# A change to a kernel

A Trainium2 kernel in Tile. Each change is traced through the code before it is run; then its result is given, and at the end why.

## The inputs

From the reference program:

~~~python
D_MODEL = 1024
BATCH = 1
SEQ = 256
DEPTH = 2
CHUNK = 64
Q_BLOCK = 128
HEAD_DIM = 64
N_HEADS_FOX = 6
N_HEADS_SB = 5
N_HEADS_DSA = 5
W_FOX = N_HEADS_FOX * HEAD_DIM
W_SB = N_HEADS_SB * HEAD_DIM
W_DSA = N_HEADS_DSA * HEAD_DIM
KV_LATENT = 128
N_IDX_HEADS = 4
IDX_DIM = 64
TOPK_MAX = 256
ROPE_THETA = 500000.0
ROPE_DIM = HEAD_DIM // 4
D_FF = 2816
N_BRANCH = 3
EPS = 1e-6
D_IN = 3 * W_FOX + N_HEADS_FOX + 3 * W_SB + W_DSA + KV_LATENT + N_IDX_HEADS * IDX_DIM + IDX_DIM + N_IDX_HEADS + N_BRANCH * D_MODEL
SWA_Q_HEADS = 8
SWA_KV_HEADS = 2
SWA_WINDOW = 128
MOBA_HEADS = 8
MOBA_BLOCK = 256
MOBA_TOPK = 3
MOBA_Q_CHUNK = 32
D_FF_2 = 4 * D_MODEL
ROPE_THETA_2 = 10000.0
NORM_EPS = 1e-6
NEG_INF = -1e30
SWA_Q_W = SWA_Q_HEADS * HEAD_DIM
SWA_KV_W = SWA_KV_HEADS * HEAD_DIM
MOBA_W = MOBA_HEADS * HEAD_DIM
IN_SPLITS = [SWA_Q_W, SWA_KV_W, SWA_KV_W, MOBA_W, MOBA_W, MOBA_W, D_MODEL, D_MODEL]
IN_W = int(sum(IN_SPLITS))
_drawn_inputs = setup_inputs
def setup_inputs(seed=0):
    out = dict(first_inputs(seed))
    for name, value in second_inputs(seed + 1).items():
        if name != "x":
            out[name + "_2"] = value
    return out
def setup_inputs(seed=0):
    import zlib
    import numpy as np
    out = dict(_drawn_inputs(seed))
    spreads = {}
    factors = {'g_kv_latent': 7.096,
     'g_idx_k': 3.031,
     'g_ffn2': 4.048,
     'g_final': 2.805,
     'rms_mix_2': 8.0,
     'q_norm_swa_2': 8.0,
     'k_norm_swa_2': 8.0,
     'q_norm_moba_2': 8.0,
     'k_norm_moba_2': 8.0,
     'swa_sinks_2': 8.0}
    for name, (base, spread) in spreads.items():
        noise = np.random.default_rng([zlib.crc32(name.encode()), seed]).standard_normal(out[name].shape)
        drawn = base * np.exp(spread * noise) if base else spread * noise
        out[name] = __import__('jax').numpy.asarray(drawn.astype(out[name].dtype))
    for name, factor in factors.items():
        out[name] = (out[name] * factor).astype(out[name].dtype)
    return out
~~~

## The kernel

This version passes the check below. Parts that the changes do not touch are left out, as marked.

~~~python
from contextlib import ExitStack
import concourse.bass as bass
import concourse.tile as tile
from concourse import mybir
from concourse._compat import with_exitstack
F32 = mybir.dt.float32
F32R = mybir.dt.float32r
BF16 = mybir.dt.bfloat16
I32 = mybir.dt.int32
AF = mybir.ActivationFunctionType
ALU = mybir.AluOpType
AX = mybir.AxisListType
PSUM = bass.MemoryType.PSUM
D = 1024
DFF = 2816
EPS = 1e-6
NEG = -1e30
BLOCKED = -3.0e38
TAKEN = -3.4e38
MAGIC = 12582912.0
NBUF = 8
NRAW = 4
NS4 = 14
NS2 = 17
LEAD = 6
SKEW_2 = 7
SKEW_1 = 6
JOB_GAP = 2
PREP_WAIT = 5
SEL_WAIT = 2
FIRST_GATES = 3
TAIL_SKEW = 3
LAST_CUTS = (0, 512, 768, 1024)
CHORE_PACE = (2, 3)
UP_WAIT = 2
ACT_WAIT = 3
P_WAIT = 4
BLOCK_WAITS = (2, 4, 4)
MERGE_WAIT = 3
PT_WAIT = 3
ROPE_WAIT = 5
PI = 3.1415925
TWO_PI = (6.28125, 0.0019350051879882812, 3.0199159819567e-07)
COLS = {}
_n = 0
for _l in range(2):
    for _k in ("g_ffn1", "g_mix", "g_ffn2"):
        COLS[_k, _l] = _n
        _n += 8
    COLS["g_kv_latent", _l] = _n
    _n += 1
COLS["c_2"] = _n
_n += 8
COLS["is_scale"] = _n
_n += 1
NCOLS = _n
@with_exitstack
def tile_kernel(ctx: ExitStack, tc: tile.TileContext, a, out, stages=99):
    nc = tc.nc
    V, S, T, G = nc.vector, nc.scalar, nc.tensor, nc.gpsimd
    def pool(name, bufs, **kw):
        return ctx.enter_context(tc.tile_pool(name=name, bufs=bufs, **kw))
    const = pool("const", 1)
    rawp = pool("rawp", NRAW)
    hip = pool("hip", NBUF)
    lop = pool("lop", NBUF)
    s4p = pool("s4p", NS4)
    s2p = pool("s2p", NS2)
    small = pool("small", 6)
    mmp = pool("mmp", 3, space=PSUM)
    trp = pool("trp", 5, space=PSUM)
    dram = pool("dram", 1, space=bass.MemoryType.DRAM)
    blocksp = pool("blocksp", 4, space=bass.MemoryType.DRAM)
    backp = pool("backp", 1)
    ctx.enter_context(tc.manual_schedule())
    def slab4(shape, dt=F32):
        return s4p.tile(shape, dt, name="s4", tag="s4")
    def slab2(shape, dt=F32):
        return s2p.tile(shape, dt, name="s2", tag="s2")
    def bank():
        return trp.tile([128, 512], F32, name="tr")
    def row(name, l, n):
        ap = a[name]
        return bass.AP(tensor=ap.tensor, offset=ap.offset + l * ap.shape[-1], ap=[[0, 128], [1, n]])
    def bc(ap, shape):
        return ap.to_broadcast(shape)
    def tk(t):
        return slice(t * 128, (t + 1) * 128)
    x = [const.tile([128, D], F32, name=f"x{t}") for t in range(2)]
    ident = const.tile([128, 128], F32, name="ident")
    cols = const.tile([128, NCOLS], F32, name="cols")
    tri = const.tile([128, 256], F32, name="tri")
    nhalf = const.tile([128, 32], F32, name="nhalf")
    identb = const.tile([128, 128], BF16, name="identb")
    masks = const.tile([128, 5, 128], BF16, name="masks")
    trir = const.tile([128, 2, 128], F32R, name="trir")
    rope1 = const.tile([128, 2, 2, 16], F32, name="rope1")
    sin2 = const.tile([128, 2, 2, 32], F32, name="sin2")
    mods = [dram.tile([12, 512], F32, name=f"mods{l}") for l in range(2)]
    modd = [dram.tile([12, 512], F32, name=f"modd{l}") for l in range(2)]
    one = const.tile([128, 32], F32, name="one")
    csil = const.tile([128, 8], F32, name="csil")
    rowb = const.tile([128, 2, 96], F32, name="rowb")
    ZERO, CAUSAL, PREV, STRICT_T = 0, 1, 2, 4
    def gcol(name, l):
        c = COLS[name, l]
        return cols[:, c:c + 8]
    def setup_late():
# ... lines 109 to 116 left out
        for dst, src in ((tri, a["tri"][:, 0:256]), (late, a["tri"][:, 256:512].rearrange("p (a b) -> p a b", a=2)), (mk, a["masks"]), (rope1, a["rope1"]), (pi, a["pos"]), (inv, bc(a["inv"][None, :], [128, 32]))):
            nc.sync.dma_start(out=dst, in_=src)
            yield 2
        for l in range(2):
            for c, n, nm in ((0, 6, "b_forget"), (8, 8, "swa_sinks_2"), (32, 64, "g_idx_k")):
                nc.sync.dma_start(out=rowb[:, l, c:c + n], in_=row(nm, l, n))
                yield 2
        yield 8
# ... lines 125 to 135 left out
        for t in range(2):
            V.tensor_scalar(ang[:, t], inv, pf[:, t:t + 1], None, op0=ALU.mult)
        for first in (True, False):
            V.tensor_scalar(n, ang, 0.15915494309189535, MAGIC, op0=ALU.mult, op1=ALU.add)
            V.tensor_scalar(n, n, -MAGIC, None, op0=ALU.add)
# ... lines 141 to 152 left out
        V.tensor_scalar(nh, nh, PI, -PI, op0=ALU.min, op1=ALU.max)
        V.tensor_scalar(ang, ang, PI, -PI, op0=ALU.min, op1=ALU.max)
        S.activation(sin2[:, :, 0], nh, AF.Sin)
        S.activation(sin2[:, :, 1], ang, AF.Sin)
        spawn(launcher())
    chains = []
    jobs = []
    def spawn(gen):
        chains.append([0, gen])
    def step():
        for c in list(chains):
            if c[0] > 1:
                c[0] -= 1
                continue
            try:
                c[0] = next(c[1]) or 1
            except StopIteration:
                chains.remove(c)
    def launcher():
        while True:
            kind = next((k for k in jobs if k[0]()), None)
            while kind is not None and kind[2]:
                spawn(kind[2].pop(0)())
                yield kind[1]
            if kind is not None:
                jobs.remove(kind)
            yield 1
    def transposes(src, n=128):
        pt = trp.tile([128, 4, 128], F32, name="tr")
        for i, s in enumerate(src):
            T.transpose(pt[:n, i, :], s, ident)
        return pt
    def chunks(src, k):
        return [src[:, i * 128:(i + 1) * 128] for i in range(k)]
    class HT:
        def __init__(self, sizes=None):
            self.q, self.done, self.blocks = {}, set(), {}
            self.at = [(i, j) for i, n in enumerate(sizes or [4] * 8) for j in range(n)]
        def tile(self, i):
            if i not in self.q:
                self.q[i] = (slab4([128, 4, 256], F32R), slab4([128, 4, 256], F32R))
            return self.q[i]
        def put(self, i, t, src, n=4):
            h, l = self.tile(i)
            S.activation(h[:, :n, tk(t)], src, AF.Copy)
            yield 1
            V.tensor_sub(l[:, :n, tk(t)], src, h[:, :n, tk(t)].bitcast(F32))
            self.done.add((i, t))
        def put_blocks(self, i, t, src):
            turned = slab2([128, 512])
            V.transpose(turned, src.rearrange("p (c j a) -> p j c a", j=4, a=32))
            if t == 0:
                self.blocks[i] = blocksp.tile([128, 4, 2, 128], F32, name="d")
            d = self.blocks[i]
            yield BLOCK_WAITS[0]
            nc.scalar.dma_start(out=d[:, :, t], in_=turned.rearrange("p (j e) -> p j e", j=4))
            if t == 0:
                return
            yield BLOCK_WAITS[1]
            back = backp.tile([128, 4, 2, 128], F32, name="back")
            for j in range(4):
                nc.scalar.dma_start(out=back[32 * j:32 * j + 32], in_=self.blocks[i].rearrange("(i a) j t e -> j a i (t e)", a=32)[j])
            yield BLOCK_WAITS[2]
            h, l = self.tile(i)
            for u in range(2):
                x_, hu, lu = back[:, :, u].rearrange("p i (c s) -> p c i s", s=32), *(z[:, :, tk(u)].rearrange("p c (i s) -> p c i s", s=32) for z in (h, l))
                S.activation(hu, x_, AF.Copy)
                yield 1
                V.tensor_sub(lu, x_, hu.bitcast(F32))
                self.done.add((i, u))
        def ready(self, kc, t):
            return (self.at[kc][0], t) in self.done
        def get(self, kc, t, p):
            i, j = self.at[kc]
            h, l = self.q[i]
            return h[:p, j, tk(t)], l[:p, j, tk(t)]
    class Block:
        def __init__(self, ap, K, n0, n, h, after, skew=0, second=None):
            self.ap, self.K, self.n0, self.n, self.h, self.after, self.skew = ap, K, n0, n, h, after, skew
            self.ps = {}
            self.cols = [(n0, 0, n)] if second is None else [(n0, 0, n // 2), (second, n // 2, n // 2)]
            self.rows = [min(128, K - k) for k in range(0, K, 128)]
    plan = []
    class Prep:
        def __init__(self, kind, A=None, sh=None, gB=None):
            self.kind, self.A, self.sh, self.gB = kind, A, sh, gB
            self.y = {}
            self.hT = HT()
            w = const.tile([128, 2, 8], F32, name=f"prep{len(preps)}")
            preps.append(self)
            self.ms = w
            self.r = [w[:, t, 4:5] for t in range(2)]
        def square(self, t, nh, o=0):
            S.activation(slab2([128, 512], BF16), x[t][:, nh * 512:(nh + 1) * 512], AF.Square, scale=1.0 / 32,
                         accum_out=self.ms[:, t, o + nh:o + nh + 1])
        def rsqrt(self, t):
            ms = self.ms[:, t]
            V.tensor_scalar(ms[:, 0:1], ms[:, 0:1], ms[:, 1:2], EPS, op0=ALU.add, op1=ALU.add)
            G.tensor_tensor(self.r[t], ms[:, 0:1], nhalf[:, 0:1], op=ALU.pow)
        def half(self, t, nh):
            xs = x[t][:, nh * 512:(nh + 1) * 512]
            ms = self.ms[:, t]
            self.square(t, nh)
            if self.kind == 1:
                if nh == 1:
                    self.rsqrt(t)
                yield 2 if nh else 6
                yield from self.put(t, nh, xs)
                return
            if self.kind == "final":
# ... lines 263 to 269 left out
            if self.kind == "final":
# ... lines 271 to 274 left out
                rr = ms[:, 5:6]
            else:
                self.rsqrt(t)
            zs = []
# ... lines 279 to 282 left out
            yield PREP_WAIT
            pts = [transposes(chunks(z, 4)) for z in zs]
            for i in range(2):
                for _ in self.hT.put(i, t, pts[i]):
                    pass
            if self.kind == "final":
                for i in range(2):
                    xs = x[t][:, i * 512:(i + 1) * 512]
                    V.tensor_scalar(xs, xs, self.r[t], None, op0=ALU.mult)
        def put(self, t, nh, src):
            pt = transposes(chunks(src, 4))
            yield 1
            tmp = slab2([128, 4, 128])
            V.tensor_tensor(tmp, pt, bc(self.A[:, nh * 4:nh * 4 + 4, None], [128, 4, 128]), op=ALU.mult)
            yield from self.hT.put(nh, t, tmp)
    preps = []
    def chores():
        nxt = None
        for l in range(2):
            w = a["w_ada_2"][l].rearrange("(p k) n -> p k n", k=8)
            for s in range(12):
                for k in range(8):
                    raw, nxt = nxt, (slab2([128, 512]), k, l, s)
                    nc.sync.dma_start(out=nxt[0], in_=w[:, k, s * 512:(s + 1) * 512])
                    yield CHORE_PACE[k % len(CHORE_PACE)]
                    while busy:
                        yield 1
                    if raw is not None:
                        accumulate(*raw)
        yield 2
        accumulate(*nxt)
    accs = []
    def accumulate(raw, k, l, s):
        c = csil[:, k:k + 1]
        if k == 0:
            accs.append(slab2([128, 512]))
            V.tensor_scalar(accs[0], raw, c, None, op0=ALU.mult)
        else:
            V.scalar_tensor_tensor(accs[0], raw, c, accs[0], op0=ALU.mult, op1=ALU.add)
        if k == 7:
            spawn(reduce_slice(l, s, accs.pop()))
    def reduce_slice(l, s, acc):
        held.append(acc)
        if s % 3 < 2:
            return
        yield 3
        while busy:
            yield 1
        ps = bank()
        for i in range(3):
            T.matmul(ps[32 * i:32 * i + 32], one, held[i], start=True, stop=True)
        held.clear()
        yield 1
        m = slab2([128, 512])
        S.activation(m[0:96], ps[0:96], AF.Copy)
        nc.sync.dma_start(out=mods[l][s - 2:s + 1], in_=m[0:96:32])
        if s < 11:
            return
        m, b, g = (slab2([12, 512]) for _ in range(3))
        V.memset(g, 1.0)
        nc.sync.dma_start(out=b, in_=a["b_ada_2"][l].rearrange("(s n) -> s n", n=512))
        for v, nm in ((1, "rms_mix_2"), (4, "rms_mlp_2")):
            nc.sync.dma_start(out=g[v * 2:v * 2 + 2], in_=a[nm][l].rearrange("(s n) -> s n", n=512))
        yield 3
        nc.sync.dma_start(out=m, in_=mods[l])
        yield 6
        V.tensor_add(m, m, b)
        V.scalar_tensor_tensor(m, m, cols[:12, COLS["is_scale"]:COLS["is_scale"] + 1], g, op0=ALU.add, op1=ALU.mult)
        nc.sync.dma_start(out=modd[l], in_=m)
        mod_done.add(l)
    held = []
    mod_done = set()
    busy = []
    def mod_row(dst, l, v):
        assert l in mod_done
        for h in range(2):
            g = slab2([128, 512])
            nc.sync.dma_start(out=g, in_=modd[l][v * 2 + h:v * 2 + h + 1, :].to_broadcast([128, 512]))
            dst.append(g)
    def plan_ffn(l, prep, w_gu, w_down, nxt, before_down=None):
        sizes = [4, 4, 4, 4, 4, 2]
        aT = HT(sizes)
        for j in range(6):
            n, c0 = sizes[j] * 128, sum(sizes[:j]) * 128
            sg = {}
            def silu(t, ps, n=n, sg=sg):
                sg[t] = slab2([128, 512])
                S.activation(sg[t][:, :n], ps[:, :n], AF.Silu, scale=prep.r[t])
                yield
            def mul(t, ps, n=n, sg=sg, j=j):
                act = slab2([128, 512])
                V.scalar_tensor_tensor(act[:, :n], ps[:, :n], prep.r[t], sg.pop(t)[:, :n], op0=ALU.mult, op1=ALU.mult)
                if n == 512:
                    yield 1
                    yield from aT.put_blocks(j, t, act)
                    return
                yield ACT_WAIT
                pt = transposes(chunks(act, n // 128))
                yield 1
                yield from aT.put(j, t, pt[:, :n // 128], n // 128)
            def both(t, ps, silu=silu, mul=mul):
                yield from silu(t, ps[:, 0:256])
                yield from mul(t, ps[:, 256:512])
            if n == 256:
                plan.append(Block(w_gu[l], D, c0, 512, prep.hT, both, second=DFF + c0))
            else:
                plan.append(Block(w_gu[l], D, c0, n, prep.hT, silu, skew=SKEW_1 * (j == 0)))
                plan.append(Block(w_gu[l], D, DFF + c0, n, prep.hT, mul))
        if before_down:
            before_down()
        for nh in range(2):
            def add(t, ps, nh=nh):
                xs = x[t][:, nh * 512:(nh + 1) * 512]
                V.scalar_tensor_tensor(xs, ps, 0.5, xs, op0=ALU.mult, op1=ALU.add)
                yield from nxt.half(t, nh)
            if nh and nxt.kind == "final":
                plan.append(lambda: busy.append(1))
            plan.append(Block(w_down[l], DFF, nh * 512, 512, aT, add))
    TS = ((0, 128), (128, 256))
    PLAIN = masks[:, CAUSAL], masks[:, ZERO:CAUSAL + 1].rearrange("p a b -> p (a b)")
    WINDOW = masks[:, CAUSAL], masks[:, PREV:PREV + 2].rearrange("p a b -> p (a b)")
    def softmax_heads(qk, mask, scales, deliver, sinks=None):
# ... lines 405 to 410 left out
        for i, sp in enumerate(sps):
            st = small.tile([128, 8], F32, name="st")
            mx, ngm = st[:, 0:2], st[:, 2:4]
            P = slab2([128, 384])
# ... lines 415 to 417 left out
            for t in range(2):
                sc = scales[i](t)[1]
                if sinks is None:
                    V.tensor_scalar(ngm[:, t:t + 1], mx[:, t:t + 1], sc, None, op0=ALU.mult)
                else:
                    V.tensor_scalar(ngm[:, t:t + 1], mx[:, t:t + 1], sc, sinks[i][1], op0=ALU.mult, op1=ALU.min)
            sts.append(st)
# ... lines 425 to 440 left out
                V.tensor_scalar(P[:, c0:c0 + w], P[:, c0:c0 + w], mx[:, t:t + 1], None, op0=ALU.mult)
        yield P_WAIT
        pts = [transposes(chunks(P, 3)) for P in Ps]
        yield 1
        PTs = []
        for pt in pts:
            PT = slab2([128, 384])
            S.activation(PT, pt[:, 0:3].rearrange("p a b -> p (a b)"), AF.Copy)
            PTs.append(PT)
        yield PT_WAIT
        for i, PT in enumerate(PTs):
            yield from deliver(i)(PT)
    EIGHTH = lambda t: (0.125, -0.125)
    def halves(n):
        return [slice(64 * e, 64 * e + 64) for e in range(n)]
    class Pairs(HT):
        def __init__(self, heads):
            super().__init__()
            self.n, self.held, self.got = heads, [], 0
        def ready(self, kc, t):
            return self.got == self.n
        def put_head(self, h, PT, v0, v1):
            self.held.append((PT, v0, v1))
            if h % 2 == 0 and h < self.n - 1:
                return
            held, self.held = self.held, []
            ps = bank()
            halves = [(ps[o:o + 64], *e) for o, e in zip((0, 64), held)]
            for p, PT, v0, v1 in halves:
                T.matmul(p[:, 0:256], v0, PT[:, 0:256], start=True, stop=False)
            for p, PT, v0, v1 in halves:
                T.matmul(p[:, 128:256], v1, PT[:, 256:384], start=False, stop=True)
            n = 64 * len(held)
            hi, lo = self.tile(0)
            yield 1
            S.activation(hi[:n, h // 2], ps[:n, 0:256], AF.Copy)
            yield 1
            V.tensor_sub(lo[:n, h // 2], ps[:n, 0:256], hi[:n, h // 2].bitcast(F32))
            self.got += len(held)
    def plan_mixer(l, prep, nxt):
        w = a["w_in"][l]
        hT, r = prep.hT, prep.r
        F = {}
        flags = set()
        def rope(v, t, heads):
            s = slab2([128, 2, 6, 16])
            z = v[:, :, 0:16]
            for cs in range(2):
                V.tensor_tensor(s[:, cs, :heads], z, bc(rope1[:, t, cs, None, :], [128, heads, 16]), op=ALU.mult)
            V.tensor_sub(v[:, :, 0:8], s[:, 0, :heads, 0:8], s[:, 1, :heads, 8:16])
            V.tensor_add(v[:, :, 8:16], s[:, 0, :heads, 8:16], s[:, 1, :heads, 0:8])
        def idx(t, ps):
            if t == 0:
                F["iT"] = slab4([128, 4, 256])
                F["wi"] = const.tile([128, 2, 8], F32, name=f"wi{l}")
                F["wkv"] = slab2([128, 128])
                nc.sync.dma_start(out=F["wkv"], in_=a["w_kv_up"][l])
            wi = F["wi"][:, t]
            iT = F["iT"]
            I = slab2([128, 512])
            S.activation(I[:, 0:448], ps[:, 0:448], AF.Copy, scale=r[t])
            S.activation(wi[:, 0:4], ps[:, 448:452], AF.Copy, scale=r[t])
            yield 1
            if t == 0:
                for u in range(2):
                    V.tensor_scalar(r8[u], r[u], 0.125, None, op0=ALU.mult)
            jk = slab2([128, 128])
            ms = wi[:, 4:6]
            V.scalar_tensor_tensor(jk, I[:, 0:128], 1.0 / 128, I[:, 0:128], op0=ALU.mult, op1=ALU.mult, accum_out=ms[:, 0:1])
# ... lines 510 to 516 left out
            yield 2
            pt = transposes(chunks(I, 4))
            yield 1
            c = COLS["g_kv_latent", l]
# ... lines 521 to 525 left out
        def index_scores():
# ... lines 527 to 530 left out
            for i in range(6):
                if i in (0, 2):
                    sps[i], sps[i + 1] = bank(), bank()
                    for t, (c0, wd) in enumerate(TS):
                        for e, rows in enumerate(halves(2)):
                            T.matmul(sps[i + e][:, c0:c0 + wd], iT[rows, i // 2, tk(t)], iT[rows, 2, 0:wd], start=True, stop=True)
                if 1 <= i < 5:
                    rls[i - 1] = slab2([128, 384])
                    S.activation(rls[i - 1], sps.pop(i - 1)[:, 0:384], AF.Relu)
                if i >= 2:
                    rl = rls.pop(i - 2)
                    for t, (c0, wd) in enumerate(TS):
                        A, c = acc[:, c0:c0 + wd], F["wi"][:, t, i - 2:i - 1]
                        if i == 2:
                            V.tensor_scalar(A, rl[:, c0:c0 + wd], c, None, op0=ALU.mult)
                        else:
                            V.scalar_tensor_tensor(A, rl[:, c0:c0 + wd], c, A, op0=ALU.mult, op1=ALU.add)
                yield 1
            for t, (c0, wd) in enumerate(TS):
                V.memset(acc[0:64, c0 + wd - 64:c0 + wd], BLOCKED)
            for _ in range(8):
                for t, (c0, wd) in enumerate(TS):
                    m8 = small.tile([128, 8], F32, name="m8")
# ... lines 554 to 561 left out
        def qc(t, ps):
            Q = slab2([128, 512])
            S.activation(Q[:, 0:320], ps[:, 0:320], AF.Copy, scale=r[t])
            while ("idx", t) not in flags:
                yield 1
            if t == 0:
# ... lines 568 to 579 left out
            yield 2
            pt = transposes(chunks(Q, 4))
            yield 1
            S.activation(F["qcT"][:, :, tk(t)], pt, AF.Copy)
            flags.add(("qc", t))
        def dsa_pair(h0):
            sel, vc, qcT = F["sel"], F["vc"], F["qcT"]
            return softmax_heads([(qcT[o, h0 // 2], qcT[o, 3]) for o in halves(min(2, 5 - h0))], (sel[:, 0:128], sel[:, 128:384]),
                                 (EIGHTH, EIGHTH), lambda i: lambda PT: yc.put_head(h0 + i, PT, vc[:, 0], vc[:, 1]))
        yb = Pairs(5)
        r8 = [prep.ms[:, t, 6:7] for t in range(2)]
        def sb_side(name, scale):
            def f(t, ps):
                if t == 0:
                    F[name] = slab4([128, 4, 256])
                z = slab2([128, 320])
                S.activation(z, ps[:, :320], AF.Copy, scale=scale[t])
                yield 3
                pt = transposes(chunks(z, 2))
                T.transpose(pt[:64, 2], z[:, 256:320], ident)
                yield 1
                S.activation(F[name][:, 0:2, tk(t)], pt[:, 0:2], AF.Copy)
                S.activation(F[name][:64, 2, tk(t)], pt[:64, 2], AF.Copy)
                flags.add((name, t))
            return f
        def value(name, n):
            def f(t, ps):
                F[name, t] = slab2([128, 512])
                S.activation(F[name, t][:, :n], ps[:, :n], AF.Copy, scale=r[t])
                flags.add((name, t))
                yield
            return f
        def sb_pair(h0):
# ... lines 613 to 615 left out
            for z, (q_, k_) in zip(zs, qk):
                T.matmul(z[:, 0:256], k_[:, 0:128], q_[:, 0:256], start=True, stop=False)
            for z, (q_, k_) in zip(zs, qk):
                T.matmul(z[:, 256:384], k_[:, 128:256], q_[:, 128:256], start=False, stop=False)
            for z in zs:
                T.matmul(z.rearrange("p (a b) -> p a b", a=2)[:, :, 0:128], identb, bc(masks[:, STRICT_T, None, :], [128, 2, 128]),
                         start=False, stop=True)
            yield 1
            es, parts_ = [], []
# ... lines 625 to 631 left out
            for z, e in zip(zs, es):
                hi, lo = slab2([128, 384], F32R), slab2([128, 384], F32R)
                V.scalar_tensor_tensor(e, z[:, 0:384], 0.0, e, op0=ALU.max, op1=ALU.add)
                S.activation(hi, e, AF.Copy)
                V.tensor_sub(lo, e, hi.bitcast(F32))
                parts_.append((hi, lo))
            yield 2
            for z, (hi, lo) in zip(zs, parts_):
                for p in (hi, lo):
                    T.matmul(z[:, 0:384], trir[:, 0], p, start=False, stop=False, skip_group_check=True)
                    T.matmul(z[:, 128:256], trir[:, 1], p[:, 256:384], start=False, stop=p is lo, skip_group_check=True)
            yield 1
            ats = []
# ... lines 645 to 649 left out
            for h, at in zip((h0, h0 + 1), ats):
                yield from yb.put_head(h, at, F["vb", 0][:, h * 64:(h + 1) * 64], F["vb", 1][:, h * 64:(h + 1) * 64])
        ya = Pairs(6)
        vf = value("va", 390)
        def va(t, ps):
            yield from vf(t, ps)
            if t == 0:
                return
            yield 1
            f = small.tile([128, 2, 6], F32, name="f")
            fa = small.tile([128, 2, 6], F32, name="fa")
# ... lines 661 to 672 left out
            T.matmul(ps[:, 0:6], tri[:, 0:128], f[:, 0], start=True, stop=True)
            T.matmul(ps[:, 8:14], tri[:, 128:256], f[:, 0], start=True, stop=False)
            T.matmul(ps[:, 8:14], tri[:, 0:128], f[:, 1], start=False, stop=True)
            yield 2
            F["c8"] = small.tile([128, 2, 8], F32, name="c8")
            V.tensor_copy(F["c8"][:, :, 0:6], ps[:, 0:16].rearrange("p (a b) -> p a b", a=2)[:, :, 0:6])
            flags.add("c8")
        def qa(t, ps):
# ... lines 681 to 688 left out
            yield 3
            pt = transposes(chunks(z, 3))
            yield 1
            S.activation(F["qe"][0:64, 0:3, tk(t)], pt[0:64, 0:3], AF.Copy)
            V.tensor_copy(F["qo"][64:128, 0:3, tk(t)], pt[64:128, 0:3])
            flags.add(("qa", t))
        def ka(t, ps):
# ... lines 696 to 702 left out
            S.activation(zo[:, :, 64:128], kv[:, :, 1], AF.Copy, scale=r[t])
            while "c8" not in flags:
                yield 1
            c = F["c8"][:, t, 0:6].rearrange("p (h e) -> p h e", e=2)
# ... lines 707 to 714 left out
        def begin():
            busy.append(1)
            S.preload_act_table_set("natural_log_exp_and_others")
            jobs.append((lambda: "sel" in flags and have("qc")(), 2 * JOB_GAP, [lambda h=h: dsa_pair(h) for h in (0, 2, 4)]))
            jobs.append((have("qb", "kb", "vb"), 6, [lambda h=h: sb_pair(h) for h in (0, 2, 4)]))
            jobs.append((have("qa", "ka", "va"), 2 * JOB_GAP, [lambda h=h: fox_pair(h) for h in (0, 2, 4)]))
        plan.append(begin)
        plan.append(Block(w, D, 2438, 452, hT, idx, skew=SKEW_1))
# ... lines 723 to 729 left out
        def fox_pair(h0):
            return softmax_heads([(F["q" + e][:, h0 // 2], F["k" + e][:, h0 // 2]) for e in "eo"], PLAIN, (EIGHTH, EIGHTH),
                                 lambda i: lambda PT: ya.put_head(h0 + i, PT, *(F["va", u][:, (h0 + i) * 64:(h0 + i + 1) * 64] for u in range(2))))
        def have(*names):
            return lambda: all((n, t) in flags for n in names for t in range(2))
        gates, mT = {}, HT()
        def gate(i, nh):
            def f(t, ps):
                gates[i, nh, t] = slab2([128, 512])
                S.activation(gates[i, nh, t], ps, AF.Copy, scale=r[t])
                yield
            plan.append(Block(w, D, 2890 + i * D + nh * 512, 512, hT, f))
# ... lines 742 to 746 left out
        for nh in range(2):
            def add(t, ps, nh=nh):
                xs = x[t][:, nh * 512:(nh + 1) * 512]
                V.tensor_add(xs, ps, xs)
                yield from nxt.half(t, nh)
            plan.append(Block(a["w_out"][l], D, nh * 512, 512, mT, add))
        plan.append(busy.clear)
    def plan_merge(nh, branches, gates, mT):
        mg = {}
        def sigmoids():
            for b in branches:
                for t in range(2):
                    g = gates[b[3], nh, t]
                    S.activation(g, g, AF.Sigmoid)
                    yield 1
        plan.append(lambda: spawn(sigmoids()))
        for j, (y, wu, K, i) in enumerate(branches):
            def f(t, ps, i=i, j=j):
                g = gates.pop((i, nh, t))
                V.tensor_tensor(g, ps, g, op=ALU.mult)
                if j:
                    V.tensor_add(mg[t], mg[t], g)
                else:
                    mg[t] = g
                if j == len(branches) - 1:
                    yield MERGE_WAIT
                    pt = transposes(chunks(mg.pop(t), 4))
                    yield 1
                    yield from mT.put(nh, t, pt)
                yield
            plan.append(Block(wu, K, nh * 512, 512, y, f))
    def plan_tables(l, F):
        NM = ("q_norm_swa_2", "k_norm_swa_2", "q_norm_moba_2", "k_norm_moba_2")
        def tables():
            F["tabs"] = slab4([128, 4, 2, 2, 2, 32])
            gs = slab2([128, 4, 64])
            for i, nm in enumerate(NM):
                nc.sync.dma_start(out=gs[:, i], in_=row(nm, l, 64))
            yield 16
            for i in range(4):
                for t in range(2):
                    for cs in range(2):
                        V.tensor_tensor(F["tabs"][:, i, t, cs], gs[:, i].rearrange("p (a b) -> p a b", a=2),
                                        bc(sin2[:, t, cs, None, :], [128, 2, 32]), op=ALU.mult)
                yield 2
        plan.append(lambda: spawn(tables()))
    def plan_mix2(l, prep, nxt, F, before_out):
# ... lines 794 to 796 left out
        def moments(src, heads, dst):
            n = heads * 64
            sq = slab2([128, 512])
            S.activation(sq[:, :n], src, AF.Square, scale=0.125)
            yield 1
            V.tensor_reduce(dst, sq[:, :n].rearrange("p (h d) -> p h d", d=64), axis=AX.X, op=ALU.add)
            V.tensor_scalar(dst, dst, EPS, None, op0=ALU.add)
            G.tensor_tensor(dst, dst, nhalf[:, :heads], op=ALU.pow)
        def rotated(src, heads, t, i, dst):
            s1, s2 = slab2([128, 8, 2, 32]), slab2([128, 8, 2, 32])
            for cs, o in ((0, s1), (1, s2)):
                tab = F["tabs"][:, i, t, cs].rearrange("p a b -> p (a b)")
                V.tensor_tensor(o[:, :heads].rearrange("p h a b -> p h (a b)"), src,
                                bc(tab[:, None, :], [128, heads, 64]), op=ALU.mult)
            V.tensor_sub(dst[:, :, 0], s1[:, :heads, 0], s2[:, :heads, 1])
            V.tensor_add(dst[:, :, 1], s1[:, :heads, 1], s2[:, :heads, 0])
        def q_side(name, i):
            def f(t, ps):
                if t == 0:
                    F[name] = slab4([128, 4, 256])
                    F[name, "r"] = const.tile([128, 2, 2, 8], F32, name=f"{name}r{l}")
                rr = F[name, "r"][:, t]
                z = slab2([128, 512])
                S.activation(z, ps, AF.Copy)
                yield from moments(z, 8, rr[:, 0])
                y = slab2([128, 8, 2, 32])
                rotated(z.rearrange("p (h d) -> p h d", d=64), 8, t, i, y)
                yield ROPE_WAIT
                V.tensor_scalar(rr[:, 1], rr[:, 0], -0.125, None, op0=ALU.mult)
                V.tensor_scalar(rr[:, 0], rr[:, 0], 0.125, None, op0=ALU.mult)
                pt = transposes(chunks(y.rearrange("p h a b -> p (h a b)"), 4))
                yield 1
                S.activation(F[name][:, :, tk(t)], pt, AF.Copy)
                flags.add((name, t))
            return f
        def normed(src, heads, t, i, y):
            rr = small.tile([128, 8], F32, name="rr")
            xn = slab2([128, 8, 64])
            z = xn[:, :heads].rearrange("p h d -> p (h d)")
            S.activation(z, src, AF.Copy)
            yield from moments(z, heads, rr[:, :heads])
            yield 2
            V.tensor_tensor(xn[:, :heads], xn[:, :heads], bc(rr[:, :heads, None], [128, heads, 64]), op=ALU.mult)
            rotated(xn[:, :heads], heads, t, i, y)
        def ka(t, ps):
# ... lines 842 to 845 left out
            y = slab2([128, 8, 2, 32])
            yield from normed(ps[:, 0:128], 2, t, 1, y[:, 0:2])
            V.tensor_copy(y[:, 4:6], bc(y[:, 0:1], [128, 2, 2, 32]))
            V.tensor_copy(y[:, 6:8], bc(y[:, 1:2], [128, 2, 2, 32]))
            yield ROPE_WAIT
            pt = transposes(chunks(y[:, 4:8].rearrange("p h a b -> p (h a b)"), 2))
            yield 1
            S.activation(F["ka"][:, 0:2, tk(t)], pt[:, 0:2], AF.Copy)
            flags.add(("ka", t))
        def kb(t, ps):
            if t == 0:
                F["kb"] = slab4([128, 4, 256])
            y = slab2([128, 8, 2, 32])
            yield from normed(ps, 8, t, 3, y)
            yield ROPE_WAIT
            pt = transposes(chunks(y.rearrange("p h a b -> p (h a b)"), 4))
            yield 1
            S.activation(F["kb"][:, :, tk(t)], pt, AF.Copy)
            flags.add(("kb", t))
        def vb(t, ps):
            F["vb", t] = slab2([128, 512])
            S.activation(F["vb", t], ps, AF.Copy)
            flags.add(("vb", t))
            yield
        ya, yb = Pairs(8), Pairs(8)
        def scales(name, h):
            return lambda t: (F[name, "r"][:, t, 0, h:h + 1], F[name, "r"][:, t, 1, h:h + 1])
        def swa_pair(h0):
            g = h0 // 4
            return softmax_heads([(F["qa"][o, h0 // 2], F["ka"][o, g]) for o in halves(2)], WINDOW,
                                 [scales("qa", h0 + i) for i in range(2)],
                                 lambda i: lambda PT: ya.put_head(h0 + i, PT, *(F["va"][:, u, g * 64:g * 64 + 64] for u in range(2))),
                                 [(rowb[:, l, 8 + h:9 + h], rowb[:, l, 16 + h:17 + h]) for h in (h0, h0 + 1)])
        def moba_pair(h0):
            return softmax_heads([(F["qb"][o, h0 // 2], F["kb"][o, h0 // 2]) for o in halves(2)], PLAIN,
                                 [scales("qb", h0 + i) for i in range(2)],
                                 lambda i: lambda PT: yb.put_head(h0 + i, PT, *(F["vb", u][:, (h0 + i) * 64:(h0 + i + 1) * 64] for u in range(2))))
        def have(*names):
            return lambda: all((n, t) in flags for n in names for t in range(2))
# ... lines 885 to 888 left out
        def gate(i, nh):
            def f(t, ps):
                gates[i, nh, t] = slab2([128, 512])
                S.activation(gates[i, nh, t], ps, AF.Copy)
                yield
            plan.append(Block(w, D, 2304 + i * D + nh * 512, 512, hT, f))
# ... lines 895 to 900 left out
        gate(0, 0)
        gate(1, 0)
        gate(0, 1)
        gate(1, 1)
        for nh in range(2):
            plan_merge(nh, ((ya, a["w_o_swa_2"][l], 512, 0), (yb, a["w_o_moba_2"][l], 512, 1)), gates, mT)
        plan.append(lambda: mod_row(gt, l, 2))
        plan.append(before_out)
        plan_res(a["w_out_2"][l], D, mT, gt, nxt)
        plan.append(busy.clear)
    def plan_res(w, K, hT, gt, nxt, cuts=(0, 512, 1024)):
        for c, e in zip(cuts, cuts[1:]):
            def add(t, ps, c=c, e=e):
                xs = x[t][:, c:e]
                tmp = slab2([128, 512])[:, :e - c]
                V.tensor_tensor(tmp, ps[:, :e - c], gt[c // 512][:, c % 512:c % 512 + e - c], op=ALU.mult)
                V.tensor_add(xs, xs, tmp)
                if nxt == "out":
                    nc.sync.dma_start(out=out[0, tk(t), c:e], in_=xs)
                elif nxt:
                    yield from nxt(t, c // 512)
                yield
            if e == 1024 and nxt:
                plan.append(lambda: busy.append(1))
            plan.append(Block(w, K, c, e - c, hT, add))
    def plan_mlp2(l, prep, gt, nxt, before_down=None, cuts=(0, 512, 1024)):
        for part in range(2):
            uT = HT()
            for j in range(4):
                def up(t, ps, j=j, uT=uT):
                    u = slab2([128, 512])
                    S.activation(u, ps, AF.Relu)
                    S.activation(u, u, AF.Square)
                    yield UP_WAIT
                    yield from uT.put_blocks(j, t, u)
                plan.append(Block(a["w_up_2"][l], D, part * 2048 + j * 512, 512, prep.hT, up, skew=SKEW_2 * (part == 0 and j == 0)))
            if part and before_down:
                before_down()
            plan_res(a["w_down_2"][l][part * 2048:(part + 1) * 2048], 2048, uT, gt, nxt if part else None, cuts if part else (0, 512, 1024))
    F2 = [{}, {}]
    p_ffn = [Prep(1, gcol("g_ffn1", 0))]
    p = p_ffn[0]
    for l in range(2):
        q = Prep(1, gcol("g_mix", l))
        plan_ffn(l, p, a["w_ffn1_gu"], a["w_ffn1_down"], q)
        plan.append("stage")
        p = Prep(1, gcol("g_ffn2", l))
        plan_mixer(l, q, p)
        plan.append("stage")
        gB = []
        q = Prep(1, gcol("g_ffn1", 1)) if l == 0 else Prep("final", [], [], gB=gB)
        if l == 1:
            def load_gB():
                for h in range(2):
                    g = slab2([128, 512])
                    ap = a["g_final"]
                    nc.sync.dma_start(out=g, in_=bass.AP(tensor=ap.tensor, offset=ap.offset + h * 512, ap=[[0, 128], [1, 512]]))
                    gB.append(g)
            plan.append(load_gB)
        plan_ffn(l, p, a["w_ffn2_gu"], a["w_ffn2_down"], q, (lambda q=q: (plan_tables(0, F2[0]), plan.append(lambda: (mod_row(q.A, 0, 1), mod_row(q.sh, 0, 0))))) if l else None)
        plan.append("stage")
        p = q
    for l in range(2):
        gt = []
        q = Prep(2, [], [])
        plan_mix2(l, p, (lambda t, nh, q=q: q.half(t, nh)), F2[l], lambda l=l, q=q, gt=gt: (mod_row(q.A, l, 4), mod_row(q.sh, l, 3), mod_row(gt, l, 5)))
        plan.append("stage")
        p = Prep(2, [], []) if l == 0 else None
        plan_mlp2(l, q, gt, "out" if p is None else (lambda t, nh, p=p: p.half(t, nh)), (lambda p=p: (plan_tables(1, F2[1]), plan.append(lambda: (mod_row(p.A, 1, 1), mod_row(p.sh, 1, 0))))) if l == 0 else None,
                  LAST_CUTS if l else (0, 512, 1024))
        plan.append("stage")
    if stages < 99:
# ... lines 973 to 976 left out
    for b in plan:
        if isinstance(b, Block):
            blocks.append(b)
        elif b != "stage":
            hooks.setdefault(len(blocks), []).append(b)
    pieces, groups = [], []
    for bi, b in enumerate(blocks):
        nk = len(b.rows)
        for g0 in range(0, nk, 4):
            gr = range(g0, min(nk, g0 + 4))
            groups.append((b, gr))
            for k0 in range(g0, gr.stop, 2):
                pieces.append((bi, len(groups) - 1, range(k0, min(gr.stop, k0 + 2))))
    units = []
    order = list(range(len(pieces)))
    lag = {}
    for bi, b in enumerate(blocks):
        if b.skew and bi:
            s = min(i for i, p in enumerate(pieces) if p[0] == bi)
            lag[s - b.skew] = lag[s] = b.skew
    lag[len(pieces) - TAIL_SKEW] = TAIL_SKEW
    i = 0
    while i < len(pieces):
        n = lag.get(i, 1)
        units += [(i + j, 0) for j in range(n)] + [(i + j, 1) for j in range(n)]
        i += n
    raws, parts = {}, {}
    def emit_dma(gi, between=()):
        b, gr = groups[gi]
        raw = rawp.tile([128, 4, 512], F32, name="raw")
        raws[gi] = raw
        k0 = gr.start
        full = len([k for k in gr if b.rows[k] == 128])
        width = 2 if between else full
        for c, o, n in b.cols:
            for i in range(0, full, width or 1):
                nc.sync.dma_start(out=raw[:, i:i + width, o:o + n],
                                  in_=b.ap[(k0 + i) * 128:(k0 + i + width) * 128, c:c + n].rearrange("(k p) n -> p k n", p=128))
                for f in between[i:i + 1]:
                    f()
            for k in gr:
                if b.rows[k] != 128:
                    nc.sync.dma_start(out=raw[:b.rows[k], k - k0, o:o + n], in_=b.ap[k * 128:k * 128 + b.rows[k], c:c + n])
    def emit_split(pi, lo_part):
        bi, gi, ks = pieces[pi]
        b = blocks[bi]
        if not lo_part:
            parts[pi] = (hip.tile([128, 2, 512], F32R, name="whi"), lop.tile([128, 2, 512], F32R, name="wlo"))
        hi, lo = parts[pi]
        o = ks.start - groups[gi][1].start
        m = len(ks)
        if pi and b.rows[ks[-1]] == 128:
            todo = [(128, slice(0, m), slice(o, o + m))]
        else:
            todo = [(b.rows[k], i, o + i) for i, k in enumerate(ks)]
        for pr, d, e in todo:
            h, src = hi[:pr, d, :b.n], raws[gi][:pr, e, :b.n]
            if lo_part:
                V.tensor_sub(lo[:pr, d, :b.n], src, h.bitcast(F32))
            else:
                S.activation(h, src, AF.Copy)
    def split_step(upto):
        nonlocal nh_, nl
        if nl < nh_:
            emit_split(nl, True)
            nl += 1
        if nh_ <= upto:
            emit_split(nh_, False)
            nh_ += 1
    nh_ = nl = freed = 0
    nd = 0
    def loads():
        nonlocal nd
        while nd < len(groups) and nd <= pieces[min(nl, len(pieces) - 1)][1] + NRAW - 1:
            emit_dma(nd)
            nd += 1
    def load_x(t, h):
        nc.sync.dma_start(out=x[t][:, h * 512:(h + 1) * 512], in_=a["x"][0, tk(t), h * 512:(h + 1) * 512])
    def first(t):
        yield 1 + t
        half1 = p0.put(t, 1, x[t][:, 512:1024])
        next(half1)
        next(half1)
        yield 1
        for _ in half1:
            pass
        yield 2
        for h in range(2):
            p0.square(t, h)
        p0.rsqrt(t)
    p0 = p_ffn[0]
    nc.sync.dma_start(out=ident, in_=a["ident"])
    load_x(0, 0)
    nc.sync.dma_start(out=cols, in_=a["cols"])
    emit_dma(0, (lambda: (load_x(1, 0), load_x(0, 1)),))
    load_x(1, 1)
    nd = 1
    V.memset(nhalf, -0.5)
    V.memset(one, 1.0)
    for t in range(2):
        half0 = p0.put(t, 0, x[t][:, 0:512])
        next(half0)
        next(half0)
        emit_split(0, bool(t))
        for _ in half0:
            pass
    nh_ = nl = 1
    for t in range(2):
        spawn(first(t))
    spawn(setup_late())
    for ui, (pi, t) in enumerate(units):
        bi, gi, ks = pieces[pi]
        b = blocks[bi]
        for hk in hooks.pop(bi, []):
            hk()
        loads()
        for wait in range(400):
            step()
            if all(b.h.ready(k, t) for k in ks):
                break
        else:
            raise RuntimeError(f"block {bi} never ready")
        while nl <= pi:
            split_step(pi)
        if t not in b.ps:
            b.ps[t] = mmp.tile([128, 512], F32, name="mm")
        ps = b.ps[t][:, :b.n]
        hi, lo = parts[pi]
        for i, k in enumerate(ks):
            pr = b.rows[k]
            xh, xl = b.h.get(k, t, pr)
            T.matmul(ps, xh, hi[:pr, i, :b.n], start=(k == 0), stop=False)
            T.matmul(ps, xh, lo[:pr, i, :b.n], start=False, stop=False)
            T.matmul(ps, xl, hi[:pr, i, :b.n], start=False, stop=(k == len(b.rows) - 1))
        if ks.stop == len(b.rows):
            spawn(b.after(t, b.ps.pop(t)))
        if t == 1:
            parts.pop(pi)
            freed += 1
        split_step(min(pi + LEAD, freed + NBUF - 1, len(pieces) - 1))
    for _ in range(60):
        step()
    if stages < 99:
        for t in range(2):
            nc.sync.dma_start(out=out[0, tk(t), :], in_=x[t])
_NATURAL = ["x", "w_ffn1_gu", "w_ffn1_down", "w_in", "b_forget", "w_kv_up", "g_idx_k", "w_up_fox", "w_up_sb", "w_up_dsa",
            "w_out", "w_ffn2_gu", "w_ffn2_down", "g_final", "w_ada_2", "b_ada_2", "rms_mix_2", "rms_mlp_2", "w_in_2", "q_norm_swa_2", "k_norm_swa_2",
            "q_norm_moba_2", "k_norm_moba_2", "swa_sinks_2", "w_o_swa_2", "w_o_moba_2", "w_out_2", "w_up_2", "w_down_2"]
def host_arrays(inputs):
    import numpy as np
    f32 = np.float32
    arr = {n: np.ascontiguousarray(inputs[n]) for n in _NATURAL}
    cols = np.empty((128, NCOLS), f32)
    for l in range(2):
        for k in ("g_ffn1", "g_mix", "g_ffn2", "g_kv_latent"):
            v = np.asarray(inputs[k])[l].reshape(-1, 128).T
            cols[:, COLS[k, l]:COLS[k, l] + v.shape[1]] = v
    cols[:, COLS["c_2"]:COLS["c_2"] + 8] = np.asarray(inputs["c_2"]).reshape(128, 8)
    cols[:, COLS["is_scale"]] = [i // 2 in (1, 4) for i in range(128)]
    arr["cols"] = cols
    arr["pos"] = np.ascontiguousarray(np.asarray(inputs["positions_2"]).reshape(2, 128).T)
    i = np.arange(128)
    arr["ident"] = np.eye(128, dtype=f32)
    le = (i[:, None] <= i[None, :]).astype(f32)
    arr["tri"] = np.concatenate([le, np.ones((128, 128), f32), -(i[:, None] >= i[None, :]).astype(f32),
                                 -np.ones((128, 128), f32)], axis=1)
    m = np.zeros((128, 3, 128), f32)
    m[:, 0][i[None, :] > i[:, None]] = NEG
# ... lines 1145 to 1154 left out
def kernel(**inputs):
    import concourse.bacc as _bacc
    from concourse.bass_utils import run_bass_kernel_spmd as _run
    nc = _bacc.Bacc("TRN2", target_bir_lowering=False, num_devices=1)
    arrays, aps = {}, {}
    for name, v in host_arrays(inputs).items():
        arrays[f"in_{name}_dram"] = v
        aps[name] = nc.dram_tensor(f"in_{name}_dram", v.shape, mybir.dt.from_np(v.dtype), kind="ExternalInput").ap()
    out = nc.dram_tensor("out_0_dram", (1, 256, D), F32, kind="ExternalOutput").ap()
# ... lines 1164 to 1168 left out
~~~

## The check

Each version is built for the chip and then run in the instruction-level simulator with its race detector on. The run must end, and the outputs must be finite and agree with the reference within bounds. A version can fail by a data race, a semaphore race, a deadlock, NaN or inf, wrong values, a read of memory that it has not written, or a refusal by the build. The simulator fills memory that was never written with NaN and refuses most reads of bytes that still belong to an earlier tile. Tile gives a tile its slot at its first write; tiles of one tag take their slots in the order in which the code first writes them, while other ready work may be reordered; a deadlock over slots is found when the kernel is built.

## Change 1, to the kernel above

~~~diff
--- before.py
+++ after.py
@@ -35,7 +35,7 @@
 UP_WAIT = 2
 ACT_WAIT = 3
 P_WAIT = 4
-BLOCK_WAITS = (2, 4, 4)
+BLOCK_WAITS = (2, 9, 9)
 MERGE_WAIT = 3
 PT_WAIT = 3
 ROPE_WAIT = 5
@@ -323,19 +323,19 @@
             spawn(reduce_slice(l, s, accs.pop()))
     def reduce_slice(l, s, acc):
         held.append(acc)
-        if s % 3 < 2:
+        if s % 4 < 3:
             return
         yield 3
         while busy:
             yield 1
         ps = bank()
-        for i in range(3):
+        for i in range(4):
             T.matmul(ps[32 * i:32 * i + 32], one, held[i], start=True, stop=True)
         held.clear()
         yield 1
         m = slab2([128, 512])
-        S.activation(m[0:96], ps[0:96], AF.Copy)
-        nc.sync.dma_start(out=mods[l][s - 2:s + 1], in_=m[0:96:32])
+        S.activation(m, ps, AF.Copy)
+        nc.sync.dma_start(out=mods[l][s - 3:s + 1], in_=m[0:128:32])
         if s < 11:
             return
         m, b, g = (slab2([12, 512]) for _ in range(3))
@@ -472,6 +472,9 @@
                 T.matmul(p[:, 128:256], v1, PT[:, 256:384], start=False, stop=True)
             n = 64 * len(held)
             hi, lo = self.tile(0)
+            if n < 128:
+                for z in (hi, lo):
+                    G.memset(z[n:128, h // 2].bitcast(F32), 0.0)
             yield 1
             S.activation(hi[:n, h // 2], ps[:n, 0:256], AF.Copy)
             yield 1
@@ -932,7 +935,12 @@
                     S.activation(u, ps, AF.Relu)
                     S.activation(u, u, AF.Square)
                     yield UP_WAIT
-                    yield from uT.put_blocks(j, t, u)
+                    if j < 2:
+                        yield from uT.put_blocks(j, t, u)
+                        return
+                    pt = transposes(chunks(u, 4))
+                    yield 1
+                    yield from uT.put(j, t, pt)
                 plan.append(Block(a["w_up_2"][l], D, part * 2048 + j * 512, 512, prep.hT, up, skew=SKEW_2 * (part == 0 and j == 0)))
             if part and before_down:
                 before_down()
@@ -1031,6 +1039,8 @@
             todo = [(b.rows[k], i, o + i) for i, k in enumerate(ks)]
         for pr, d, e in todo:
             h, src = hi[:pr, d, :b.n], raws[gi][:pr, e, :b.n]
+            if pr < 128:
+                G.memset((lo if lo_part else hi)[pr:128, d, :b.n].bitcast(F32), 0.0)
             if lo_part:
                 V.tensor_sub(lo[:pr, d, :b.n], src, h.bitcast(F32))
             else:
@@ -1103,11 +1113,10 @@
         ps = b.ps[t][:, :b.n]
         hi, lo = parts[pi]
         for i, k in enumerate(ks):
-            pr = b.rows[k]
-            xh, xl = b.h.get(k, t, pr)
-            T.matmul(ps, xh, hi[:pr, i, :b.n], start=(k == 0), stop=False)
-            T.matmul(ps, xh, lo[:pr, i, :b.n], start=False, stop=False)
-            T.matmul(ps, xl, hi[:pr, i, :b.n], start=False, stop=(k == len(b.rows) - 1))
+            xh, xl = b.h.get(k, t, 128)
+            T.matmul(ps, xh, hi[:, i, :b.n], start=(k == 0), stop=False)
+            T.matmul(ps, xh, lo[:, i, :b.n], start=False, stop=False)
+            T.matmul(ps, xl, hi[:, i, :b.n], start=False, stop=(k == len(b.rows) - 1))
         if ks.stop == len(b.rows):
             spawn(b.after(t, b.ps.pop(t)))
         if t == 1:
~~~

### Trace

1. The diff, hunk by hunk:
- `BLOCK_WAITS` goes from (2, 4, 4) to (2, 9, 9). It spaces the stages of `put_blocks`: tags `d` and `back`, with `backp` holding one buffer.
- `reduce_slice` groups four slices. It writes `ps[96:128]`, holds four `s2` tiles, copies 128 rows and stores rows `s-3..s` of `mods`.
- `put_head` adds a Pool memset of `hi`/`lo` rows 64:128 for an odd last head (s4 slabs).
- `up` in `plan_mlp2` uses `put_blocks` only for j = 0, 1. For j = 2, 3 it uses TensorE transposes (tag `tr`).
- `emit_split` adds a Pool memset of rows `pr:128` in `hip`/`lop` tiles.
- The main matmuls read all 128 partitions.

2. Slice grouping. Slices 0..11 fire at s = 3, 7, 11, storing rows 0:4, 4:8 and 8:12. `m[0:128:32]` picks partitions 0, 32, 64, 96, four rows for four. The old grouping fired at 2, 5, 8, 11. The last group still reaches the `s < 11` tail and `mod_done`.

3. Is output start 96 legal? `one` is [128, 32], so each product covers 32 partitions. The Trainium skill (TensorE page) lists column starts 0/32/64/96. Each output is one quadrant of one bank, and `start=True` clears that quadrant's bits only. The ScalarE copy reads 128 written partitions. The hardware rule admits it. The printed lines do not show whether the builder has a narrower rule, so a small risk stays.

4. Do four held tiles exhaust `s2`? At worst there are 4 held, 1 accumulating and 2 raw tiles, against 3 + 1 + 2 before, out of 17. `chores` stops accumulating while `busy`. One slot fewer remains for the mixer. Its exact peak lies partly in omitted lines (softmax_heads, sb_pair), so no failure is established here.

5. Are the padded rows all written? K = 320 gives rows [128, 128, 64]. For k = 2, `emit_split` takes the per-row branch. The first call zeroes hi[64:128] and the lo call zeroes lo[64:128] over `:b.n`. `Pairs(5)` has h = 4, n = 64, and zeroes chunk 2 rows 64:128 of both parts over 256 columns. The matmul reads exactly those bytes, and zero times zero adds nothing. DFF = 2816 is 22 full chunks, and the other K values are multiples of 128. Pool writes SBUF only, starting at partition 64. The values are sound. The memsets go through an F32 view of tiles later read as F32R; zero is exact in either, and no printed line shows a builder rule against it.

6. `up` for j = 2, 3: `transposes(chunks(u, 4))` gives a [128, 4, 128] bank, and `put(j, t, pt)` copies it and subtracts into `tile(j)`, marking (j, t) done. This is the normal layout. The `put_blocks` path for j = 0, 1 produces the same layout, so feature order in `w_down_2` still matches.

7. Now the waits with one `back` buffer. In the t = 1 chain the lines are `yield BLOCK_WAITS[1]`, then `nc.scalar.dma_start(out=back[...])`, then `yield BLOCK_WAITS[2]`, then `S.activation(hu, x_, AF.Copy)` for u = 0. One step later come its `V.tensor_sub` and the u = 1 activation, and one step after that the last `tensor_sub`. `step()` turns `yield n` into n steps. With the write at step W, the old reads were at W+4, W+5 and W+6. The new reads are at W+9, W+10 and W+11.

8. When does the next block write `back`? Each unit makes one `step()` if its inputs are ready. In `plan_ffn` two put_blocks blocks are separated by a silu block: two blocks of 4 pieces and 2 tokens, 16 units. The next write is at W+16, after W+11, so the FFN survives.

9. In `plan_mlp2` the up blocks are adjacent. K = 1024 gives 8 chunks, 4 pieces, 8 units per block. In part 1 the t = 1 chain of j = 0 spawns at the last unit of its block, and that of j = 1 exactly 8 units later. `prep.hT` has been ready since part 0, so no extra steps are inserted. The second `back` write is emitted at W+8, before the first reads at W+9.

10. Part 0 is tighter. Skew 7 makes the units pieces s..s+6 with t = 0, then the same with t = 1. Block 0 (s..s+3) ends t = 1 at unit 11, while block 1's last piece s+7 ends t = 1 at unit 16. The gap is 5, so the second write falls at W+5 against reads at W+9 to W+11.

11. Did the old version also cross at gap 5? Its activations at W+4 and W+5 were emitted before the second write, because the older chain is stepped first. Only the VectorE subtract at W+6 came later, on another engine, and its input was already there. The ScalarE-queue DMA could wait for it without a cycle.

12. In the new order, the scalar queue holds DMA of back(j=0), DMA of back(j=1), then the activation reading back(j=0). The second DMA needs the only slot, released after all readers of the first tile. Two of those readers are ScalarE activations behind that DMA on the same instruction stream. Neither can proceed. Could reordering rescue it? The kernel enters `tc.manual_schedule()`, which points to streams kept in written order; an automatic scheduler could lift the ready activation ahead. The printed lines favour the former.

13. Ranking: the cycle over the single `back` slot follows on every run with written order, first at up blocks j = 0, 1 of the first `plan_mlp2`. Start partition 96 and the F32 memset into F32R tiles are lesser possible refusals. Wrong values are not indicated. The forecast is a slot deadlock, found while building.

Verdict before the run: it deadlocks (chance of passing: 20 in 100).

### Result

The version deadlocked.

~~~text
DeadlockException: Deadlock detected!
Tile back_12651 (needed by I-12652, InstDMACopy from kernel.py::214) is waiting for a slot of tag 'back' (without tag= or offset=, a tile's tag is its name) of pool 'backp' (bufs=1); all of that tag's slots are held by back_12582.
Tile raw_12682 (needed by I-12683, InstDMACopy from kernel.py::1021) is waiting for a slot of tag 'raw' (without tag= or offset=, a tile's tag is its name) of pool 'rawp' (bufs=4); all of that tag's slots are held by raw_12497, raw_12542, raw_12580, raw_12639.
If the tiles on a line above must be live at the same time, raise bufs= for their tag or give some of them another tag.
  line 1173, in kernel: with tile.TileContext(nc) as tc:
~~~

## Trying a fix

Steps 10 to 12 found this fault. `back_12651` is the second write, by I-12652 on the ScalarE queue; `back_12582` still awaits activations behind it. `raw_12682` is stalled too. Activations at W+w and W+w+1 must precede W+5, so w is 4.

~~~diff
--- before.py
+++ after.py
@@ -36,5 +36,5 @@
 ACT_WAIT = 3
 P_WAIT = 4
-BLOCK_WAITS = (2, 9, 9)
+BLOCK_WAITS = (2, 9, 4)
 MERGE_WAIT = 3
 PT_WAIT = 3
~~~

Both activations on the old `back` tile now come at W+4 and W+5, before the next DMA because the older chain steps first. The middle wait of 9 shifts all chains alike. A second 4 KiB `back` buffer could overfill SBUF, so `backp` stays at one. Remaining risks are the F32 memsets on F32R tiles and the matmul output at partition 96. Chance of passing: 80 in 100.

The patched version passed the check.

The run confirms that with a third entry of 4 the cycle does not arise, and that 4 held slices, output start 96 and the padded memsets pass build and simulator; nothing was run on a chip. The patch cures the fault and gives up the longer wait from load to readers. "so w is 4" is an upper limit. The SBUF doubt about a second buffer partly guessed at left-out tiles. Holding each later load until the readers are written would also do.

## Why change 1 failed

What decides is written order kept per engine against the one slot of `backp`: a fill on the ScalarE stream may not be written before the ScalarE readers of the earlier tile. The rule comes from the code and the message. With (2, 4, 4), both activations were written before the next fill, the older chain stepping first; the VectorE subtract that came after it stands on another stream, so the fill could wait for it without a cycle.

On a chip. The build stops while the instructions are being ordered, so no program exists and nothing reaches a chip.

The trace in hindsight. The trace's forecast was right. Step 12 decided it, resting on the gaps counted in steps 9 and 10. Step 12's reading of `tc.manual_schedule()` as written order was an inference, which the result bears out. Step 4 rested on left-out lines for the `s2` peak. The doubts of steps 3 and 5, output start 96 and the F32 memset into F32R tiles, are settled for build and simulator: the patched version keeps both, as it keeps the four held slices. The trace did not foresee the `raw` line, likely a consequence rather than a second fault, since it is gone with the first.

To carry over. When a wait between filling a single-buffer tile and reading it grows in a manually ordered kernel, compare it with the smallest gap between two fills, skewed blocks included. A fill on the same engine queue as the readers must be written after the earlier tile's readers on that queue.
